# A change to a kernel

A Trainium2 kernel in raw Bass. Each change is traced through the code before it is run; then its result is given, and at the end why.

## The inputs

From the reference program:

~~~python
D_MODEL = 1024
BATCH = 1
SEQ = 256
DEPTH = 1
CHUNK = 64
Q_BLOCK = 128
EPS = 1e-6
FOX_HEADS = 4
FOX_DIM = 128
GDN_HEADS = 4
GDN_DK = 128
GDN_DV = 128
GDN_CONV = 4
SB_HEADS = 4
SB_DIM = 128
MEM_TOKENS = 256
MEM_HEADS = 4
MEM_DIM = 128
D_FF = 2816
FFN_CONV = 3
N_BRANCH = 3
FOX_W = FOX_HEADS * FOX_DIM
GDN_KW = GDN_HEADS * GDN_DK
GDN_VW = GDN_HEADS * GDN_DV
SB_W = SB_HEADS * SB_DIM
MEM_W = MEM_HEADS * MEM_DIM
IN_SPLITS = (
    FOX_W, FOX_W, FOX_W, FOX_HEADS,
    GDN_KW, GDN_KW, GDN_VW, GDN_HEADS, GDN_HEADS, GDN_VW,
    SB_W, SB_W, SB_W,
    N_BRANCH * D_MODEL,
)
N_IN = sum(IN_SPLITS)
RET_WIDTH = D_MODEL // 2
RET_HEADS = 4
RET_HEAD_DIM = RET_WIDTH // RET_HEADS
CONV_WIDTH = D_MODEL - RET_WIDTH
CONV_GROUPS = 8
CONV_K = 3
MIX_WIDTH = RET_WIDTH + CONV_WIDTH
IN_COLS = 4 * RET_WIDTH + 3 * CONV_WIDTH
CHUNK_2 = 128
ROPE_BASE = 10000.0
N_GROUPS = 8
EXPERTS_PER_GROUP = 8
N_EXPERTS = N_GROUPS * EXPERTS_PER_GROUP
TOP_K = 2
MOE_BLOCK = 128
def setup_inputs(seed=0):
    out = dict(first_inputs(seed))
    for name, value in second_inputs(seed + 1).items():
        if name != "x":
            out[name + "_2"] = value
    return out
def setup_inputs(seed=0):
    import zlib
    import numpy as np
    out = dict(_drawn_inputs(seed))
    spreads = {}
    factors = {'fox_qnorm': 5.192,
     'fox_knorm': 7.632,
     'gdn_onorm': 3.56,
     'gate_bias': 8.0,
     'norm_xq': 8.0,
     'norm_mem': 8.0,
     'mq_norm': 8.0,
     'mk_norm': 8.0,
     'ffn_conv_b': 4.565,
     'ret_gn_w_2': 5.577,
     'norm2_w_2': 3.207,
     'router_g_b_2': 8.0,
     'router_e_b_2': 8.0,
     'final_norm_w_2': 2.845}
    for name, (base, spread) in spreads.items():
        noise = np.random.default_rng([zlib.crc32(name.encode()), seed]).standard_normal(out[name].shape)
        drawn = base * np.exp(spread * noise) if base else spread * noise
        out[name] = __import__('jax').numpy.asarray(drawn.astype(out[name].dtype))
    for name, factor in factors.items():
        out[name] = (out[name] * factor).astype(out[name].dtype)
    return out
~~~

## The kernel

This version passes the check below. Parts that the changes do not touch are left out, as marked.

~~~python
from contextlib import ExitStack
import numpy as np
import concourse.bass as bass
from concourse import mybir
ALU = mybir.AluOpType
ACT = mybir.ActivationFunctionType
F32 = mybir.dt.float32
I32 = mybir.dt.int32
BF16 = mybir.dt.bfloat16
F32R = mybir.dt.float32r
AX = mybir.AxisListType.X
P = 128
T = 256
TT = T // P
D = 1024
DC = D // P
H = 4
CHUNK = 64
LEVELS = (1, 2, 4, 8, 16, 32)
FC = 2816 // P
E = 64
CAP = 32
GROUP = 4
NG = E // GROUP
MAXPASS = T // CAP
EPS = 1e-6
SCALE = P ** -0.5
NEG = -1e30
ROWS_W = 64 + H
SLOT = 4096
UNIT = 2048
RAW = 5
HIGH = 3
def columns(*parts):
    at, n = {}, 0
    for name, width in parts:
        at[name] = slice(n, n + width)
        n += width
    return at, n
C1, NC1 = columns(("ident", P), ("ones", 256), ("inv1024", P), ("eps", 1), ("before", P), ("slots", CAP),
                  ("first", E), ("steps", MAXPASS - 1),
                  ("inv128", P), ("tri", P), ("fox_mask", 384), ("sb_neg", 384), ("sb_mask", 384), ("chunk_mask", P),
                  ("levels", P * len(LEVELS)), ("sel", H * 256), ("negsel", H * P), ("reset", T))
C1_EARLY = C1["inv128"].start
C2, NC2 = columns(("rot", P), ("cosq", T), ("sinq", T), ("cosk", T), ("sink", T), ("decay", H * 384))
SM, NSM = columns(("norm_mix", DC), ("norm_xq", DC), ("norm_mem", DC), ("norm_ffn", DC), ("norm1", DC),
# ... lines 47 to 53 stand in the diff
UNITS += ["U0", "U1"]
for _j in range(FC // 2):
    UNITS += [f"U{_c}" for _c in (2 * _j + 2, 2 * _j + 3) if _c < FC] + [f"D{_j}"]
UNITS += [f"{_w}{_u}" for _w in ("q2", "k2", "v2", "gc2", "u2", "gb2", "g2", "o20", "o21") for _u in range(2)]
ORDER = {name: n for n, name in enumerate(UNITS)}
def program(nc, c1_in, c2_in, sm_in, rb_in, x_in, mem_in, dense_in, rows_w_in, router_w_in, final_w_in, experts_in, out):
    with ExitStack() as ctx:
        sems = {}
        def sem(name):
            if name not in sems:
                sems[name] = ctx.enter_context(nc.semaphore(name))
            return sems[name]
        WORDS = 57128
        arena_at = -(-nc.sbuf_base // 32) * 32
        arena = ctx.enter_context(nc.sbuf_tensor("arena", [P, WORDS], F32))
        psum = ctx.enter_context(nc.psum_tensor("psum", [P, 8, 512], F32))
        warm_out = ctx.enter_context(nc.sbuf_tensor("warm_out", [P, 16], F32))
        n_iter_i = ctx.enter_context(nc.sbuf_tensor("n_iter_i", [P, 1], I32))
        def half(v, w=T):
            return v.rearrange("p (a b) -> p a b", b=w)
        def placed(name, at, shape, dtype=F32):
            assert at + int(np.prod(shape)) <= WORDS, (name, at, shape)
            t = nc.alloc_sbuf_tensor_at(name, [P, *shape], dtype, offset=arena_at + 4 * at)
            return t[(slice(None),) * (1 + len(shape))]
        def rounded(name, at, *shape):
            return placed(name, at, shape, F32R)
        def carve(stage, at, *parts):
            tensors = {}
            for name, *shape in parts:
                tensors[name] = placed(f"{stage}_{name}", at, shape)
                at += int(np.prod(shape))
            return tensors, at
        A, FREE = carve("a", 0, ("gdn_qk", H, 2, T), ("gdn_v", H, T), ("kd", 2 * H, 2, P), ("k_in", 2 * H, P),
# ... lines 87 to 90 left out
        w_high = rounded("w_high", RING + RAW * UNIT, HIGH, UNIT)
        RINGS_END = RING + (RAW + HIGH) * UNIT
# ... lines 93 to 95 left out
        c1, sm, rb, x, h, sq = (B[k] for k in ("c1", "sm", "rb", "x", "h", "sq"))
        H_AT = LATE - 3 * DC * T
        h_high, h_low = rounded("h_high", H_AT, DC, T), rounded("h_low", H_AT + DC * T, DC, T)
        AB, _ = carve("a", LATE, ("t", 2 * H, P), ("u", 2 * H, P), ("fox_q", H, T), ("fox_k", H, T), ("fox_v", TT, 512),
                      ("sb_q", H, T), ("sb_k", H, T), ("sb_v", TT, 512), ("gz", H, T), ("v_in", 2 * H, P),
# ... lines 101 to 111 left out
        M_G = LATE + 4 * W4
        m_gained = rounded("m_gained_high", M_G, DC, T), rounded("m_gained_low", M_G + DC * T, DC, T)
# ... lines 114 to 151 left out
        class Banks:
# ... lines 153 to 166 left out
            def wait(self, eng, unit):
                n = self.units[unit]
                eng.wait_ge(*self.full(unit))
                return psum[:, self.banks[n % len(self.banks)], :]
            def release(self, eng, unit):
                eng.sem_inc(sem(f"{self.name}_empty{self.units[unit] % len(self.banks)}"), 1)
            def emptied(self, ins, unit):
                ins.then_inc(sem(f"{self.name}_empty{self.units[unit] % len(self.banks)}"), 1)
        proj = Banks("proj", (0, 1, 2, 3))
# ... lines 176 to 191 left out
        LAST = len(UNITS) - 1
        def place(name):
            return (ORDER[name] - LAST - 1) % RAW
        def loaded(name):
            n = place(name)
            return sem(f"unit_loaded{n}"), 16 * (1 + len([u for u in UNITS[:ORDER[name]] if place(u) == n]))
        def high(name):
            return w_high[:, ORDER[name] % HIGH, :]
        def low(name):
            return w_low[:, place(name), :]
        NORMS = ("mix", "mem", "xq", "ffn", "n1", "n2", "final")
# ... lines 203 to 206 left out
        GAINED = ("mix", "ffn", "n1")
# ... lines 208 to 214 left out
        def _(pe):
# ... lines 216 to 234 left out
            def unit(name, src=HI, ready=None, order=range(DC), by_chunk=False):
                w, seen = parts(name, DC), [0]
                ps = half(proj.fill(pe, name))
                for k, i in [(k, i) for k in order for i in range(2)] if by_chunk else [(k, i) for i in range(2) for k in order]:
                    chunk_ready(ready, k, seen)
                    last = product(ps[:, i, :], chunk_of(w, k, slice(i * P, (i + 1) * P)), chunk_of(src, k, slice(None)),
                                   k == order[0] and not (by_chunk and i), k == order[-1], skip_group_check=by_chunk)
                proj.filled(last, name)
                done[name] = proj.full(name)
# ... lines 244 to 256 left out
                for i in range(2):
                    n = 2 * (u % 2) + i
                    for k in range(H):
                        chunk_ready((ready, lambda k: k + 1) if u == 0 else None, k, seen)
                        last = product(ps[:, i, :], chunk_of(w, k, slice(n * P, (n + 1) * P)), chunk_of(src, k, slice(None)),
                                       k == 0, k == H - 1)
                proj.filled(last, f"{tile}{u}")
                done[name] = proj.full(f"{tile}{u}")
            def mean_square(name, first=0, last=DC):
                ps = aux.fill(pe, f"ms_{name}") if first == 0 else psum[:, 4 + aux.units[f"ms_{name}"] % 4, :]
                for k in range(first, last):
                    pe.wait_ge(sem("squares"), quarter(name, k // 2))
                    ins = mm(ps[:, 0:T], C("inv1024"), sq[:, k, :], start=(k == 0), stop=(k == DC - 1))
                if last == DC:
                    aux.filled(ins, f"ms_{name}")
            def head_sums(name, ready, src, width, weights="inv128", heads=range(H), counted=0):
                for hd in heads:
                    ps = aux.fill(pe, f"{name}{hd}")
                    pe.wait_ge(sem(ready), counted + hd + 1)
                    aux.filled(mm(ps[:, 0:width], C(weights, n=P), src(hd), start=True, stop=True), f"{name}{hd}")
            pe.wait_ge(sem("warm_ready"), 2)
            for _ in range(84):
                mm(psum[:, 7, 0:P], warm_zero, warm_zero, start=True, stop=True)
            ps = half(proj.fill(pe, "gq0"))
            w = [v.rearrange("p (k n) -> p k n", k=DC) for v in (high("gq0"), low("gq0"))]
            for k in range(DC):
                if k % 4 == 0:
                    pe.wait_ge(sem("w_low"), k // 4 + 1)
                pe.wait_ge(sem("gained_low"), gained("mix", k))
                for i in range(2):
                    last = product(ps[:, i, :], chunk_of(w, k, slice(i * P, (i + 1) * P)), chunk_of(m_gained, k, slice(None)),
                                   k == 0 and i == 0, k == DC - 1, skip_group_check=True)
            proj.filled(last, "gq0")
# ... lines 290 to 304 stand in the diff
            pe.wait_ge(sem("late_consts_loaded"), 16)
            pe.wait_ge(sem("gdn_rows"), 1)
            for unit_name, rows_of in (("tok", ((0, 64), (1, 64))), ("tok_beta", ((2, 32),))):
                ps = aux.fill(pe, unit_name)
                for t in range(TT):
                    for j, (row, base) in enumerate(rows_of):
                        o = (len(rows_of) * t + j) * H
                        last = mm(ps[:, o:o + H], A["rows"][base:base + H, row, t * P:(t + 1) * P],
                                  ident[base:base + H, base:base + H], start=True, stop=True)
                aux.filled(last, unit_name)
            for q in range(2):
                ps = half(aux.fill(pe, f"decay{q}"))
                for i in range(2):
                    hd = 2 * q + i
                    last = mm(ps[:, i, :], C("sel", H, hd * 256, P, 64), A["rows"][64:64 + H, 0, :], start=True, stop=True)
# ... lines 320 to 326 stand in the diff
                                       ("v", lambda hd: A["gdn_v"][:, hd, t * P:(t + 1) * P], "gdn_v")):
                    pe.wait_ge(sem(ready), H)
                    ps = aux.fill(pe, f"turn_{nm}{t}")
                    for hd in range(H):
                        last = nc.tensor.transpose(ps[:, hd * P:(hd + 1) * P], src(hd), ident)
                    aux.filled(last, f"turn_{nm}{t}")
            unit("sq1")
            for t in range(TT):
                for q in range(2):
                    ps = half(aux.fill(pe, f"kk{t}{q}"))
                    for i in range(2):
                        hd = 2 * q + i
                        tk = A["gdn_qk"][:, hd, :, t * P:(t + 1) * P]
                        last = mm(ps[:, i, :], tk[:, 1, :], tk, start=True, stop=True)
                    aux.filled(last, f"kk{t}{q}")
            def fox_scores(hd):
                ps = aux.fill(pe, f"fs{hd}")
                if hd == 0:
                    pe.wait_ge(sem("fox_c"), 1)
                pe.wait_ge(sem("fox_normed"), H + hd + 1)
                cs = A["rows"][0:H, 3, :]
                for t, (lo, n) in enumerate(((0, P), (P, T))):
                    o = ps[:, lo:lo + n]
                    mm(o, A["fox_q"][:, hd, t * P:(t + 1) * P], A["fox_k"][:, hd, 0:n], start=True, stop=False)
                    mm(o, C("negsel", H, hd * P, P), cs[:, 0:n], start=False, stop=False)
                    last = mm(o, cs[:, t * P:(t + 1) * P], C("sel", H, hd * 256, n), start=False, stop=True)
                aux.filled(last, f"fs{hd}")
            def fox_turn(hd):
                ps = aux.fill(pe, f"fpt{hd}")
                pe.wait_ge(sem("fox_p"), hd + 1)
                for j in range(3):
                    last = nc.tensor.transpose(ps[:, j * P:(j + 1) * P],
                                               A["s"][:, hd % 2, (0, 128, 256)[j]:(0, 128, 256)[j] + P], ident)
# ... lines 360 to 367 left out
            def sb_scores(hd):
                ps = aux.fill(pe, f"sz{hd}")
                if hd == 0:
                    pe.wait_ge(sem("sb_qkv"), 6)
                q, k = A["sb_q"][:, hd, :], A["sb_k"][:, hd, :]
# ... lines 373 to 461 left out
            for lv in range(len(LEVELS)):
# ... lines 463 to 466 left out
                elif lv < 3:
                    unit_tok(f"sv{lv - 1}")
# ... lines 469 to 732 left out
        def _(act):
            chain = [0]
            ac = nc.scalar.activation
            def link(ins):
                chain[0] += 1
                ins.then_inc(sem("act_chain"), 1)
                act.wait_ge(sem("act_chain"), chain[0])
# ... lines 740 to 744 left out
            def root(unit, out, n=T):
# ... lines 746 to 749 left out
                act.sem_inc(sem("root_ready"), 1)
# ... lines 751 to 762 left out
                    ac(dst[:, k, :], src[:, k, :], ACT.Copy, scale=S_(gain, k)).then_inc(sem("gained_high"), 1)
            w_next = [0]
            def ahead(name, n=HIGH):
                while w_next[0] <= min(ORDER[name] + n, LAST):
                    w = UNITS[w_next[0]]
                    act.wait_ge(*loaded(w))
                    if w_next[0] >= HIGH:
                        act.wait_ge(*done[UNITS[w_next[0] - HIGH]])
                    ac(high(w), raw[:, place(w), :], ACT.Copy).then_inc(sem("w_high"), 1)
                    w_next[0] += 1
            act.dma_start(sm, sm_in).then_inc(sem("small_loaded"), 16)
            act.wait_ge(sem("warm_ready"), 2)
            ac(warm_out[0:1, 0:1], warm_out[0:1, 15:16], ACT.Sqrt)
            warmed[0] += 1
            act.wait_ge(sem("small_loaded"), 16)
            def first_high(hf):
                c = slice(hf * UNIT // 2, (hf + 1) * UNIT // 2)
                act.wait_ge(sem("first_half_loaded") if hf == 0 else loaded(UNITS[0])[0], 16)
                ac(high(UNITS[0])[:, c], raw[:, place(UNITS[0]), c], ACT.Copy).then_inc(sem("w_high"), 1)
            for hf in range(2):
                act.wait_ge(sem(f"x_loaded{hf}"), 16)
                for k in range(hf * DC // 2, (hf + 1) * DC // 2):
                    ac(m_gained[0][:, k, :], x[:, k, :], ACT.Copy, scale=S_("norm_mix", k)).then_inc(sem("gained_high"), 1)
                first_high(hf)
            w_next[0] = 1
            squares("mix", x, lambda q: (sem(f"x_loaded{q // 2}"), 16))
            ahead(UNITS[0], 2)
            act.wait_ge(sem("consts_loaded"), 16)
            root("ms_mix", sq[:, 0, :])
            high_parts("mix", A["h"], h_high)
            cv = lambda ch, tap: S_("gdn_conv", 4 * ch + tap)
            def conv_dst(ch):
                return A["gdn_qk"][:, ch % H, ch // H, :] if ch < 2 * H else A["gdn_v"][:, ch % H, :]
# ... lines 796 to 801 stand in the diff
                        ps = half(proj.wait(act, f"{nm}{u}"))
                    for i in range(2):
# ... lines 804 to 809 stand in the diff
            ac(rw[0:H, 4, :], ps[0:H, 0:T], ACT.Abs, bias=S_("rows", 0, 0, H))
            ac(rw[64:64 + H, 4, :], ps[64:64 + H, 0:T], ACT.Abs, bias=S_("rows", 2, 64, H))
            link(ac(rw[32:32 + H, 2, :], ps[32:32 + H, 0:T], ACT.Sigmoid))
            ac(rw[0:H, 4, :], rw[0:H, 4, :], ACT.Exp, scale=-1.0)
            ac(A["st"][64:64 + H, 30:31], S_("rows", 1, 64, H), ACT.Exp)
            link(ac(rw[64:64 + H, 4, :], rw[64:64 + H, 4, :], ACT.Exp, scale=-1.0))
            ac(rw[0:H, 5, :], rw[0:H, 4, :], ACT.Ln, bias=1.0)
            ac(rw[64:64 + H, 5, :], rw[64:64 + H, 4, :], ACT.Ln, bias=1.0).then_inc(sem("rows_ln"), 1)
            for ch in range(3 * H):
                act.wait_ge(sem("gdn_conv"), ch + 1)
# ... lines 820 to 835 stand in the diff
            ahead("fq1")
            act.wait_ge(sem("gdn_tail"), 1)
            ac(rw[64:64 + H, 1, :], rw[64:64 + H, 1, :], ACT.Exp).then_inc(sem("gdn_rows"), 1)
            for u in range(2):
                ps = proj.wait(act, f"fq{u}")
                proj.emptied(ac(A["fox_q"][:, 2 * u:2 * u + 2, :], half(ps), ACT.Copy), f"fq{u}")
                ahead(f"fq{u}")
            ahead("fk0")
            act.wait_ge(sem("gdn_cols"), 1)
            ac(A["tok"][:, :, 12:16], A["tok"][:, :, 0:4], ACT.Exp).then_inc(sem("gdn_egc"), 1)
            for q in range(2):
                ps = aux.wait(act, f"decay{q}")
                ac(A["eg"][:, 2 * q:2 * q + 2, :], half(ps), ACT.Exp).then_inc(sem("gdn_eg"), 1)
            ahead("fk1")
            for un in range(2 * H):
                act.wait_ge(sem("gdn_expo"), un + 1)
                ac(A["t"][:, un, :], A["t"][:, un, :], ACT.Exp).then_inc(sem("gdn_dt"), 1)
            for u in range(2):
                ps = proj.wait(act, f"fk{u}")
                link(ac(A["fox_k"][:, 2 * u:2 * u + 2, :], half(ps), ACT.Copy))
                proj.release(act, f"fk{u}")
                ahead(f"fk{u}")
            act.wait_ge(sem("gdn_k"), H)
            for hd in range(H):
                ac(sq[:, hd, :], A["fox_q"][:, hd, :], ACT.Square).then_inc(sem("fox_sq"), 1)
            for hd in range(H):
                ac(sq[:, H + hd, :], A["fox_k"][:, hd, :], ACT.Square).then_inc(sem("fox_sq"), 1)
            for j, nm in enumerate("qk"):
                ahead(f"fv{j}")
                for hd in range(H):
                    root(f"fss_{nm}{hd}", sq[:, j * H + hd, :])
            for u in range(2):
                ps = half(proj.wait(act, f"fv{u}"))
                proj.emptied(ac(A["fox_v"][:, :, u * 256:(u + 1) * 256], ps, ACT.Copy), f"fv{u}")
                ahead(f"fv{u}")
            def sb_evac(u):
                nm = ("sq", "sk", "sv")[u // 2]
                ps = half(proj.wait(act, f"{nm}{u % 2}"))
                if nm == "sv":
                    link(ac(A["sb_v"][:, :, (u % 2) * 256:(u % 2 + 1) * 256], ps, ACT.Copy))
                else:
                    c = slice(2 * (u % 2), 2 * (u % 2) + 2)
                    link(ac(A["sb_q" if nm == "sq" else "sb_k"][:, c, :], ps, ACT.Copy, scale=SCALE if nm == "sq" else 1.0))
# ... lines 879 to 885 stand in the diff
                for hd in range(H):
                    un = t * H + hd
                    ac(A["k_in"][:, un, :], ps[:, hd * P:(hd + 1) * P], ACT.Copy, scale=A["tok"][:, t, 16 + hd:17 + hd])
                    last = ac(A["k_tail"][:, un, :], ps[:, hd * P:(hd + 1) * P], ACT.Copy,
                              scale=A["tok"][:, t, 4 + hd:5 + hd])
                aux.emptied(last, f"turn_k{t}")
                ps = aux.wait(act, f"turn_v{t}")
                for hd in range(H):
                    un = t * H + hd
                    last = ac(A["v_in"][:, un, :], ps[:, hd * P:(hd + 1) * P], ACT.Copy,
                              scale=A["tok"][:, t, 8 + hd:9 + hd])
                aux.emptied(last, f"turn_v{t}")
            sb_evac(1)
            sb_evac(2)
            def solve_evac(lv, t):
                ps = aux.wait(act, f"x{lv}{t}")
                if lv == 0:
                    act.wait_ge(sem("fox_normed"), 2 * H)
                for hd in range(H):
                    un = t * H + hd
                    last = ac(A["xx"][:, un, :], ps[:, hd * P:(hd + 1) * P], ACT.Copy,
                              scale=A["tok"][:, t, 8 + hd:9 + hd])
                link(last)
                aux.release(act, f"x{lv}{t}")
                act.sem_inc(sem("gdn_xx"), 1)
            def softmax_exp(buf, st, pre, hd, spans):
                act.wait_ge(sem(f"{pre}_max"), hd + 1)
                for t, (lo, n) in enumerate(spans):
                    last = ac(buf[:, hd % 2, lo:lo + n], buf[:, hd % 2, lo:lo + n], ACT.Exp,
                              bias=st[:, 8 * (hd % 2) + 2 + t:8 * (hd % 2) + 3 + t],
                              accum_out=st[:, 8 * (hd % 2) + 4 + t:8 * (hd % 2) + 5 + t])
                last.then_inc(sem(f"{pre}_exp"), 1)
            FSP = ((0, P), (P, T))
            def turned(name, hd, buf, n, done):
# ... lines 920 to 922 left out
                act.sem_inc(sem(done), 1)
# ... lines 924 to 935 left out
            for lv in range(len(LEVELS)):
                solve_evac(lv, 0)
                solve_evac(lv, 1)
                if lv < 3:
                    sb_evac(3 + lv)
                between()
                between()
            for t in range(TT):
# ... lines 944 to 947 left out
                act.sem_inc(sem("gdn_w"), 1)
# ... lines 949 to 962 left out
            def gates(b, hf, p):
# ... lines 964 to 975 left out
                act.sem_inc(sem("gate"), 1)
# ... lines 977 to 1008 left out
            def mem_keys(u):
# ... lines 1010 to 1013 left out
                act.sem_inc(sem("mem_sq_k"), 2)
# ... lines 1015 to 1022 left out
            for u in range(2):
# ... lines 1024 to 1027 left out
                act.sem_inc(sem("mem_sq_q"), 2)
                ahead(f"mq{u}")
            def mem_values(u):
                ps = half(proj.wait(act, f"mv{u}"))
                proj.emptied(ac(M["v"][:, :, u * 256:(u + 1) * 256], ps, ACT.Copy), f"mv{u}")
# ... lines 1033 to 1039 left out
            def mem_exp(hd):
# ... lines 1041 to 1048 left out
                act.sem_inc(sem("mem_exp"), 1)
# ... lines 1050 to 1068 left out
            def tap(c):
# ... lines 1070 to 1078 left out
                for g in range(2):
                    ch = g * FC + c
                    last = ac(F["y"][:, c % 3, g, :], ps[:, g, :], ACT.Identity, bias=S_("ffn_b", ch),
                              scale=S_("ffn_conv", 3 * ch + 2))
                last.then_inc(sem("ffn_tap"), 1)
                ahead(f"U{c}")
            def silu(c):
                act.wait_ge(sem("ffn_conv"), c + 1)
                ac(F["sa"][:, c % 3, :], F["y"][:, c % 3, 0, :], ACT.Silu).then_inc(sem("ffn_silu"), 1)
# ... lines 1088 to 1097 left out
            def turn_raw(nm, u):
# ... lines 1099 to 1101 left out
                act.sem_inc(sem("raw_qk"), 1)
# ... lines 1103 to 1112 left out
            for u in range(2):
# ... lines 1114 to 1116 left out
                act.sem_inc(sem("ret_v"), 1)
                ahead(f"v2{u}")
            def ret_out(hd):
# ... lines 1120 to 1124 left out
                act.sem_inc(sem("ret_o"), 1)
            for u in range(2):
# ... lines 1127 to 1129 left out
                act.sem_inc(sem("conv_gc"), 1)
# ... lines 1131 to 1143 left out
            for u in range(2):
                act.wait_ge(sem("conv_in"), u + 1)
                for i in range(2):
                    ch = 2 * u + i
                    last = ac(R["cat"][:, H + ch, :], R["gc"][:, ch, :], ACT.Copy, scale=S_("conv2", 3 * ch + 2))
# ... lines 1149 to 1151 left out
            for u in range(2):
# ... lines 1153 to 1155 left out
                act.sem_inc(sem("conv_gb"), 1)
                ahead(f"gb2{u}")
            for u in range(2):
                ps = proj.wait(act, f"g2{u}")
                link(ac(R["g"][:, 2 * u:2 * u + 2, :], half(ps), ACT.Silu))
                proj.release(act, f"g2{u}")
                act.sem_inc(sem("ret_g"), 1)
# ... lines 1163 to 1185 left out
            warm(ACT.Silu)
            act.wait_ge(sem("n_iter"), 1)
            n_iter = act.value_load(n_iter_i[0:1, 0:1], min_val=NG, max_val=NG * MAXPASS)
            with act.Fori(0, n_iter) as i:
                act.wait_ge(sem("xt_lo"), i + 1)
                ac(X["xt"][:, 0:4, :], half(psum[:, 4, :], P), ACT.Copy).then_inc(sem("xt_lo_kept"), 1)
                for j in range(GROUP):
                    q = i * GROUP + (j + 1)
                    act.wait_ge(sem("gate_up"), q)
                    ac(X["sil"], psum[:, GU_BANK[j % 2], 0:P], ACT.Silu).then_inc(sem("e_silu"), 1)
# ... lines 1196 to 1206 left out
        def _(dve):
            V = nc.vector
            chain = [0]
            def link(ins):
                chain[0] += 1
                ins.then_inc(sem("dve_chain"), 1)
                dve.wait_ge(sem("dve_chain"), chain[0])
# ... lines 1214 to 1218 left out
            def normalise(name, src, dst, gain, parts=None):
                rs = sq[:, 0, :]
                inverse_root(rs)
                def low_part(q):
                    c = slice(2 * q, 2 * q + 2)
                    dve.wait_ge(sem("input_high"), quarter(name, q))
                    V.tensor_tensor(parts[1][:, c, :], dst[:, c, :], parts[0][:, c, :].bitcast(F32),
                                    ALU.subtract).then_inc(sem("input_low"), 1)
                for k in range(DC):
                    last = V.scalar_tensor_tensor(dst[:, k, :], src[:, k, :], S_(gain, k), rs, ALU.mult, ALU.mult)
                    last.then_inc(sem("normed"), 1)
                    if parts and k >= 3 and k % 2:
                        low_part(k // 2 - 1)
                if parts:
                    low_part(DC // 2 - 1)
            def split(high_part, low_part, src):
                link(V.tensor_copy(high_part, src))
                return V.tensor_tensor(low_part, src, high_part.bitcast(F32), ALU.subtract)
            H_PARTS = (h_high, h_low)
            def gained_low(name, src, gain, parts, k):
                dve.wait_ge(sem("gained_high"), gained(name, k))
                V.scalar_tensor_tensor(parts[1][:, k, :], src[:, k, :], S_(gain, k), parts[0][:, k, :].bitcast(F32),
                                       ALU.mult, ALU.subtract).then_inc(sem("gained_low"), 1)
            def ffn_low(*ks):
                for k in ks:
                    gained_low("ffn", x, "norm_ffn", f_gained, k)
            def n1_low(*ks):
                for k in ks:
                    gained_low("n1", x, "norm1", r_gained, k)
            w_next = [0]
            def lows(name, n=0):
                while w_next[0] <= min(ORDER[name] + n, LAST):
                    w = UNITS[w_next[0]]
                    dve.wait_ge(sem("w_high"), w_next[0] + 2)
                    V.tensor_tensor(low(w), raw[:, place(w), :], high(w).bitcast(F32),
                                    ALU.subtract).then_inc(sem("w_low"), 1)
                    w_next[0] += 1
            V.memset(warm_zero, 0.0).then_inc(sem("warm_ready"), 1)
            V.memset(warm_out[0:1, :], 1.0).then_inc(sem("warm_ready"), 1)
            dve.wait_ge(sem("small_loaded"), 16)
            def first_low(hf):
                c = slice(hf * UNIT // 2, (hf + 1) * UNIT // 2)
                dve.wait_ge(sem("w_high"), hf + 1)
                V.tensor_tensor(low(UNITS[0])[:, c], raw[:, place(UNITS[0]), c], high(UNITS[0])[:, c].bitcast(F32),
                                ALU.subtract).then_inc(sem("w_low"), 1)
            for hf in range(2):
                dve.wait_ge(sem(f"x_loaded{hf}"), 16)
                for k in range(hf * DC // 2, (hf + 1) * DC // 2):
# ... lines 1267 to 1274 stand in the diff
            nu = 0
            for nm, first in (("gq", 0), ("gk", H), ("gv", 2 * H)):
                for u in range(2):
                    ps = half(proj.wait(dve, f"{nm}{u}"))
                    if nm == "gq":
                        scaled = A["fox_q"][:, 2 * u:2 * u + 2, :]
                        link(V.tensor_tensor(scaled, ps, sq[:, 0:1, :].broadcast_to([P, 2, T]), ALU.mult))
                        proj.release(dve, f"{nm}{u}")
                        dve.sem_inc(sem("up_scaled"), 1)
                        ps = scaled
                    nu += 1
                    dve.wait_ge(sem("gdn_tap"), nu)
                    for s in (1, 2, 3):
                        for i in range(2):
                            ch = first + 2 * u + i
                            o = conv_dst(ch)[:, s:T]
                            ins = V.scalar_tensor_tensor(o, ps[:, i, 0:T - s], S_("gdn_conv", 4 * ch + 3 - s), o,
                                                         ALU.mult, ALU.add)
                            if s == 3:
                                ins.then_inc(sem("gdn_conv"), 1)
                        if s < 3:
                            link(ins)
# ... lines 1297 to 1303 stand in the diff
            rw = A["rows"]
            V.tensor_scalar(rw[0:H, 4, :], ps[0:H, 0:T], S_("rows", 0, 0, H), 0.0, ALU.add, ALU.min)
            link(V.tensor_scalar(rw[64:64 + H, 4, :], ps[64:64 + H, 0:T], S_("rows", 2, 64, H), 0.0, ALU.add, ALU.max))
            V.tensor_tensor(rw[0:H, 4, :], rw[0:H, 4, :], rw[0:H, 5, :], ALU.subtract)
            link(V.tensor_tensor(rw[64:64 + H, 4, :], rw[64:64 + H, 4, :], rw[64:64 + H, 5, :], ALU.add))
            aux.emptied(V.tensor_tensor_scan(rw[0:H, 3, :], C("ones", H), rw[0:H, 4, :], 0.0, ALU.mult, ALU.add), "rows")
            link(V.tensor_scalar(rw[64:64 + H, 4, :], rw[64:64 + H, 4, :], A["st"][64:64 + H, 30:31], -1.0, ALU.mult, ALU.mult))
            dve.sem_inc(sem("fox_c"), 1)
            link(V.tensor_tensor_scan(rw[64:64 + H, 0, :], C("reset", H, base=64), rw[64:64 + H, 4, :], 0.0, ALU.mult, ALU.add))
            g4 = half(rw[64:64 + H, 0, :], CHUNK)
            V.tensor_tensor(half(rw[64:64 + H, 1, :], CHUNK),
                            g4[:, :, CHUNK - 1:CHUNK].broadcast_to([H, T // CHUNK, CHUNK]), g4,
                            ALU.subtract).then_inc(sem("gdn_tail"), 1)
            lows("fk1")
            for hd in range(H):
                if hd == 2:
                    lows("fv0")
                rs = sq[:, 2 * hd:2 * hd + 2, :]
                inverse_root(rs)
                V.scalar_tensor_tensor(A["gdn_qk"][:, hd, 0, :], A["gdn_qk"][:, hd, 0, :], SCALE, rs[:, 0, :],
                                       ALU.mult, ALU.mult)
                V.tensor_tensor(A["gdn_qk"][:, hd, 1, :], A["gdn_qk"][:, hd, 1, :], rs[:, 1, :],
                                ALU.mult).then_inc(sem("gdn_k"), 1)
            ps = aux.wait(dve, "tok")
            aux.emptied(V.tensor_copy(A["tok"][:, :, 0:8], half(ps[:, 0:16], 8)), "tok")
            ps = aux.wait(dve, "tok_beta")
            link(V.tensor_copy(A["tok"][:, :, 8:12], half(ps[:, 0:8], 4)))
            aux.release(dve, "tok_beta")
            dve.sem_inc(sem("gdn_cols"), 1)
            dve.wait_ge(sem("gdn_egc"), 1)
            V.tensor_tensor(A["tok"][:, :, 16:20], A["tok"][:, :, 8:12], A["tok"][:, :, 12:16],
                            ALU.mult).then_inc(sem("gdn_beg"), 1)
            lows("fv1")
# ... lines 1337 to 1355 left out
            def decayed(t):
                for q in range(2):
# ... lines 1358 to 1360 left out
                    for i in range(2):
                        hd = 2 * q + i
                        dt = A["t"][:, 2 * hd + t, :].rearrange("p (a b) -> p a b", a=1).broadcast_to([P, 2, P])
# ... lines 1364 to 1366 left out
            def lm(lv):
                m = C("levels", lo=lv * P, n=P).rearrange("p (a b) -> p a b", a=1).broadcast_to([P, 2 * H, P])
# ... lines 1369 to 1378 left out
            def solve_sub(lv, t, nm):
                ps = half(aux.wait(dve, f"{nm}{lv}{t}"), P)
                o = A[nm][:, t * H:(t + 1) * H, :]
                src = ident.rearrange("p (a b) -> p a b", a=1).broadcast_to([P, H, P]) if lv == 0 else o
                link(V.tensor_tensor(o, src, ps, ALU.subtract))
                aux.release(dve, f"{nm}{lv}{t}")
                dve.sem_inc(sem(f"gdn_{nm}"), 1)
# ... lines 1386 to 1406 left out
            def head_out(unit, hd, dst, done):
# ... lines 1408 to 1410 left out
                dve.sem_inc(sem(done), 1)
# ... lines 1412 to 1441 left out
            def state(n):
# ... lines 1443 to 1452 left out
                dve.sem_inc(sem("gdn_state"), 1)
            def vnew(n):
# ... lines 1455 to 1459 left out
                dve.sem_inc(sem("gdn_vnew"), 1)
# ... lines 1461 to 1466 left out
            def sb_masked(hd):
# ... lines 1468 to 1471 left out
                dve.sem_inc(sem("sb_s"), 1)
            ng = [0]
            def mix(b, hf, p):
# ... lines 1475 to 1491 left out
                dve.sem_inc(sem("gate_used"), 1)
                ng[0] += 1
            sbout = lambda hd: head_out("spv", hd, yc, "yc")
            state(0); lows("ga10"); sb_keep(0); lows("ga11"); sb_keep(1); mix("a", 0, 0); vnew(1); mix("a", 0, 1); sb_masked(0)
            state(1); sb_masked(1); lows("oa_1"); sbout(0); mix("a", 1, 0); lows("gc00"); sbout(1); vnew(2); mix("a", 1, 1)
# ... lines 1497 to 1499 left out
            mix("c", 0, 0); lows("gc11"); mix("c", 0, 1)
            for hd in range(H):
# ... lines 1502 to 1507 left out
                link(V.tensor_tensor(o, o, A["gz"][:, hd, :], ALU.mult))
                split(yb[0][:, hd, :], yb[1][:, hd, :], o).then_inc(sem("yb"), 1)
            mix("c", 1, 0); mix("c", 1, 1)
            lows("gb10")
            mix("b", 0, 0); lows("gb11"); mix("b", 0, 1); lows("ob_1")
            lows("out00"); mix("b", 1, 0); mix("b", 1, 1); lows("out10")
            def residual(names, n=0):
                for nm in names:
# ... lines 1516 to 1519 left out
                    dve.sem_inc(sem("x_added"), 1)
# ... lines 1521 to 1523 left out
            normalise("mem", M["mem"], M["mem"], "norm_mem", hm)
# ... lines 1525 to 1527 left out
            normalise("xq", x, M["mem"], "norm_xq", H_PARTS)
            lows("mv0")
            V.tensor_scalar(M["st"][:, 24:25], S_("mq"), SCALE, None, ALU.mult)
# ... lines 1531 to 1545 left out
            def mem_norm_p(hd):
# ... lines 1547 to 1550 left out
                V.tensor_tensor(o, o, st[:, 6:8].rearrange("p (a b) -> p a b", b=1).broadcast_to([P, TT, T]),
# ... lines 1552 to 1564 left out
            normalise("ffn", x, M["mem"], "norm_ffn", H_PARTS)
            def scaled(c):
                ps = half(proj.wait(dve, f"up{c}"))
                link(V.tensor_tensor(F["up"][:, c, :, :], ps, sq[:, 0:1, :].broadcast_to([P, 2, T]), ALU.mult))
                proj.release(dve, f"up{c}")
                dve.sem_inc(sem("up_scaled"), 1)
# ... lines 1571 to 1573 left out
            def taps(c):
                ps = half(proj.wait(dve, f"up{c}")) if c >= 2 else F["up"][:, c, :, :]
                dve.wait_ge(sem("ffn_tap"), c + 1)
                for s in (1, 2):
                    for g in range(2):
                        ch = g * FC + c
                        o = F["y"][:, c % 3, g, s:T]
                        last = V.scalar_tensor_tensor(o, ps[:, g, 0:T - s], S_("ffn_conv", 3 * ch + 2 - s), o,
# ... lines 1582 to 1585 left out
                dve.sem_inc(sem("ffn_conv"), 1)
# ... lines 1587 to 1592 left out
            for c in range(FC + 1):
# ... lines 1594 to 1597 left out
                if c < FC - 1:
                    lows(f"U{c}", HIGH)
# ... lines 1600 to 1602 left out
            for b in range(4):
# ... lines 1604 to 1607 left out
                dve.sem_inc(sem("x_added"), 1)
# ... lines 1609 to 1612 left out
            normalise("n1", x, R["cat"], "norm1", H_PARTS)
# ... lines 1614 to 1619 left out
            def rotary(nm):
                cos, sin = (R["c2"][:, C2[f"{f}{nm}"]].rearrange("p (a b) -> p a b", a=1).broadcast_to([P, 2, T])
                            for f in ("cos", "sin"))
                for q in range(2):
# ... lines 1624 to 1629 left out
                    dve.sem_inc(sem("ret_qk"), 1)
# ... lines 1631 to 1634 left out
            def ret_decay(hd):
# ... lines 1636 to 1641 left out
                dve.sem_inc(sem("ret_p"), 1)
# ... lines 1643 to 1647 left out
            def conv_in(u):
# ... lines 1649 to 1653 left out
                dve.sem_inc(sem("conv_in"), 1)
            conv_in(0)
            for hd in range(H):
# ... lines 1657 to 1660 left out
                dve.sem_inc(sem("ret_d"), 1)
# ... lines 1662 to 1664 left out
            for u in range(2):
                dve.wait_ge(sem("conv_tap"), u + 1)
                for s in (1, 2):
                    for i in range(2):
                        ch = 2 * u + i
                        o = R["cat"][:, H + ch, s:T]
                        last = V.scalar_tensor_tensor(o, R["gc"][:, ch, 0:T - s], S_("conv2", 3 * ch + 2 - s), o,
# ... lines 1672 to 1703 left out
            dve.sem_inc(sem("zeroed"), 1)
# ... lines 1705 to 1708 left out
            dve.sem_inc(sem("n2_factor"), 1)
# ... lines 1710 to 1716 left out
            dve.sem_inc(sem("group_max"), 1)
# ... lines 1718 to 1727 left out
            for t in range(TT):
                oh = X["one_g"][:, t, :].rearrange("p (a b) -> p a b", b=1).broadcast_to([P, 8, 8])
# ... lines 1730 to 1743 left out
            for t in range(TT):
                oh = X["one_g"][:, t, :].rearrange("p (a b) -> p a b", b=1).broadcast_to([P, 8, 8])
                ee = r[:, t, 56:64].rearrange("p (a b) -> p a b", a=1).broadcast_to([P, 8, 8])
# ... lines 1747 to 1757 left out
            dve.sem_inc(sem("ranked"), 1)
            def places(g0):
                for t in range(TT):
                    rk = X["rank"][:, t, bass.ds(g0, GROUP)]
                    last = V.tensor_tensor(half(X["s"][:, t, :], CAP),
                                           C("slots").rearrange("p (a b) -> p a b", a=1).broadcast_to([P, GROUP, CAP]),
                                           rk.rearrange("p (a b) -> p a b", b=1).broadcast_to([P, GROUP, CAP]),
                                           ALU.is_equal)
                last.then_inc(sem("placed"), 1)
            def gated(g0):
                for t in range(TT):
                    gt = X["gate"][:, t, bass.ds(g0, GROUP)]
                    s = X["s"][:, t, :].rearrange("p (a r c) -> p a r c", a=GROUP, r=1).broadcast_to([P, GROUP, 4, CAP])
                    last = V.tensor_tensor(X["sg"][:, t, :].rearrange("p (a r c) -> p a r c", a=GROUP, r=4), s,
                                           gt.rearrange("p (a r c) -> p a r c", r=1, c=1).broadcast_to([P, GROUP, 4, CAP]),
# ... lines 1773 to 1790 left out
            for t in range(TT):
                oh = X["one_g"][:, t, :].rearrange("p (a b) -> p a b", b=1).broadcast_to([P, 8, 8])
                ee = r[:, t, 40:48].rearrange("p (a b) -> p a b", a=1).broadcast_to([P, 8, 8])
# ... lines 1794 to 1823 left out
        def _(sp):
            for hf in range(2):
# ... lines 1826 to 1828 left out
                sp.dma_start(raw[:, place(UNITS[0]), c], dense_in[0][:, c]).then_inc(
                    sem("first_half_loaded") if hf == 0 else loaded(UNITS[0])[0], 16)
# ... lines 1831 to 1840 left out
            for n, name in enumerate(UNITS):
                if n >= RAW:
                    sp.wait_ge(*done[UNITS[n - RAW]])
# ... lines 1844 to 1866 left out
            sp.wait_ge(*done[UNITS[LAST - RAW + 2]])
            load_down(0, 0)
            sp.wait_ge(*done[UNITS[LAST]])
# ... lines 1870 to 1896 left out
def constants():
# ... lines 1898 to 1937 left out
    put(c2, C2, "cosq", cos * SCALE)
    put(c2, C2, "sinq", sin * SCALE)
# ... lines 1940 to 1949 left out
def kernel(**inputs):
# ... lines 1951 to 1962 left out
    for name, key in (("norm_mix", "norm_mix"), ("norm_xq", "norm_xq"), ("norm_mem", "norm_mem"), ("norm_ffn", "norm_ffn"),
# ... lines 1964 to 1976 left out
    for name, width in (("fq", 512), ("fk", 512), ("fv", 512), ("ff", 4), ("gq", 512), ("gk", 512), ("gv", 512), ("gb", 4),
                        ("ga", 4), ("gz", 512), ("sq", 512), ("sk", 512), ("sv", 512), ("gate", 3072)):
# ... lines 1979 to 1984 left out
    dense = np.empty((len(UNITS), P, UNIT), f32)
# ... lines 1986 to 1990 left out
    for name in ("gq", "gk", "gv", "gz", "fq", "fk", "fv", "sq", "sk", "sv"):
# ... lines 1992 to 2012 left out
    rb = np.ascontiguousarray(np.broadcast_to(
        np.concatenate([a["router_g_b_2"][0], a["router_e_b_2"][0].reshape(-1)])[None, :], (P, 72)))
    final_w = np.ascontiguousarray(np.broadcast_to(a["final_norm_w_2"].reshape(1, D), (P, D)).astype(f32))
# ... lines 2016 to 2036 left out
~~~

## The check

Each version is built for the chip and then run in the instruction-level simulator with its race detector on. The run must end, and the outputs must be finite and agree with the reference within bounds. A version can fail by a data race, a semaphore race, a deadlock, NaN or inf, wrong values, a read of memory that it has not written, or a refusal by the build. The simulator fills memory that was never written with NaN and refuses most reads of bytes that still belong to an earlier tile. The race detector takes semaphore waits and drains, with what follows from them, as order. Queue order serves between TensorE's matmuls and transposes, except in the row-tile case below; on another engine it does not order a compute instruction's write after an earlier compute instruction's read, whatever the distance. It also counts as data races, when nothing orders them, two engines on one PSUM bank and 32-partition quadrant, reads included; two matmuls from different row tiles of one tiling mode into one bank and quadrant; and two Pool instructions in which different Q7 cores both read or both write the same 16 partitions, the cores being counted from each operand's start partition. A wait on an engine's compute instruction covers its earlier compute instructions. Most reads of SBUF or PSUM bytes last written under another tensor's name are refused, padding included.

## Change 1, to the kernel above

~~~diff
--- before.py
+++ after.py
@@ -47,7 +47,8 @@
                   ("norm2", DC), ("final", DC), ("fox_q", 1), ("fox_k", 1), ("gdn_o", 1), ("mq", 1), ("mk", 1),
                   ("ret_gn", H), ("gate_b", 3 * DC), ("gdn_conv", 48), ("ffn_conv", 6 * FC), ("ffn_b", 2 * FC),
                   ("conv2", 12), ("rows", 3))
-UNITS = [f"{_w}{_u}" for _w in ("gq", "gk", "gv", "gz", "fq", "fk", "fv", "sq", "sk", "sv") for _u in range(2)]
+UNITS = ["gq0", "gq1", "sq0", "gk0", "gk1", "gz0", "gv0", "gz1", "gv1"]
+UNITS += [f"{_w}{_u}" for _w in ("fq", "fk", "fv", "sq", "sk", "sv") for _u in range(2) if f"{_w}{_u}" != "sq0"]
 for _b in "acb":
     UNITS += [f"g{_b}00", f"g{_b}01", f"o{_b}_0", f"g{_b}10", f"g{_b}11", f"o{_b}_1"]
 UNITS += [f"{_w}{_u}" for _w in ("out0", "out1", "mk", "mq", "mv", "mo_") for _u in range(2)]
@@ -290,15 +291,15 @@
             done["gq0"] = proj.full("gq0")
             pe.wait_ge(sem("consts_loaded"), 16)
             mean_square("mix")
-            unit("gq1", m_gained)
+            unit("gq1", m_gained); unit("sq0", m_gained)
             unit("gk0", HI, split_input("mix")); unit("gk1")
-            unit("gv0"); unit("gv1")
+            unit("gz0"); unit("gv0")
+            unit("gz1"); unit("gv1")
             pe.wait_ge(sem("rows_w_loaded"), 16)
             ps = aux.fill(pe, "rows")
             for k in range(DC):
                 last = mm(ps[0:ROWS_W, 0:T], A["rows_w"][:, k, :], A["h"][:, k, :], start=(k == 0), stop=(k == DC - 1))
             aux.filled(last, "rows")
-            unit("gz0"); unit("gz1")
             unit("fq0"); unit("fq1")
             head_sums("gss", "gdn_sq", lambda hd: sq[:, 2 * hd:2 * hd + 2, :].rearrange("p a b -> p (a b)"), 512, "ones")
             unit("fk0"); unit("fk1")
@@ -320,7 +321,6 @@
                 aux.filled(last, f"decay{q}")
             unit_tok("fv0"); unit_tok("fv1")
             head_sums("fss_q", "fox_sq", lambda hd: sq[:, hd, :], T)
-            unit("sq0")
             head_sums("fss_k", "fox_sq", lambda hd: sq[:, H + hd, :], T, counted=H)
             for t in range(TT):
                 for nm, src, ready in (("k", lambda hd: A["gdn_qk"][:, hd, 1, t * P:(t + 1) * P], "gdn_k"),
@@ -796,6 +796,7 @@
             for nm, first in (("gq", 0), ("gk", H), ("gv", 2 * H)):
                 for u in range(2):
                     if nm == "gq":
+                        ahead(f"gq{u}")
                         act.wait_ge(sem("up_scaled"), u + 1)
                         ps = A["fox_q"][:, 2 * u:2 * u + 2, :]
                     else:
@@ -804,6 +805,12 @@
                         ch = first + 2 * u + i
                         last = ac(conv_dst(ch), ps[:, i, :], ACT.Copy, scale=cv(ch, 3))
                     last.then_inc(sem("gdn_tap"), 1)
+                    if nm + str(u) in ("gk1", "gv0"):
+                        gz = int(nm == "gv")
+                        ahead(f"{nm}{u}")
+                        ps = proj.wait(act, f"gz{gz}")
+                        proj.emptied(ac(A["gz"][:, 2 * gz:2 * gz + 2, :], half(ps), ACT.Silu), f"gz{gz}")
+                        ahead(f"gz{gz}")
                     ahead(f"{nm}{u}")
             ps = aux.wait(act, "rows")
             rw = A["rows"]
@@ -820,16 +827,12 @@
                 ins = ac(conv_dst(ch), conv_dst(ch), ACT.Silu)
                 ins.then_inc(sem("gdn_silu" if ch < 2 * H else "gdn_v"), 1)
                 if ch in (2 * H - 1, 3 * H - 1):
-                    ahead(f"gz{ch // (3 * H - 1)}")
+                    ahead(f"fq{ch // (3 * H - 1)}")
             for hd in range(H):
                 act.wait_ge(sem("gdn_silu"), H + hd + 1)
                 if hd == 0:
                     act.wait_ge(sem("normed"), chunks("mix"))
                 ac(sq[:, 2 * hd:2 * hd + 2, :], A["gdn_qk"][:, hd, :, :], ACT.Square).then_inc(sem("gdn_sq"), 1)
-            for u in range(2):
-                ps = proj.wait(act, f"gz{u}")
-                proj.emptied(ac(A["gz"][:, 2 * u:2 * u + 2, :], half(ps), ACT.Silu), f"gz{u}")
-                ahead(f"gz{u}")
             ahead("fq0")
             for hd in range(H):
                 root(f"gss{hd}", sq[:, 2 * hd:2 * hd + 2, :], 512)
@@ -879,7 +882,6 @@
                 proj.release(act, f"{nm}{u % 2}")
                 act.sem_inc(sem("sb_qkv"), 1)
                 ahead(f"{nm}{u % 2}")
-            sb_evac(0)
             act.wait_ge(sem("gdn_beg"), 1)
             for t in range(TT):
                 ps = aux.wait(act, f"turn_k{t}")
@@ -1267,8 +1269,9 @@
                     gained_low("mix", x, "norm_mix", m_gained, k)
                 first_low(hf)
             w_next[0] = 1
+            lows("sq0")
+            normalise("mix", x, A["h"], "norm_mix", H_PARTS)
             lows("gk0")
-            normalise("mix", x, A["h"], "norm_mix", H_PARTS)
             V.tensor_scalar(A["st"][:, 24:25], S_("fox_q"), SCALE, None, ALU.mult)
             def conv_dst(ch):
                 return A["gdn_qk"][:, ch % H, ch // H, :] if ch < 2 * H else A["gdn_v"][:, ch % H, :]
@@ -1297,7 +1300,13 @@
                     dve.wait_ge(sem("gdn_conv"), 2 * nu)
                     if nm != "gq":
                         proj.release(dve, f"{nm}{u}")
-                    lows(f"{nm}{u}", HIGH)
+                    if nm + str(u) == "gq1":
+                        ps = half(proj.wait(dve, "sq0"))
+                        link(V.scalar_tensor_tensor(A["sb_q"][:, 0:2, :], ps, SCALE, sq[:, 0:1, :].broadcast_to([P, 2, T]),
+                                                    ALU.mult, ALU.mult))
+                        proj.release(dve, "sq0")
+                        dve.sem_inc(sem("sb_qkv"), 1)
+                    lows({"gq0": "gk1", "gq1": "gz0", "gk0": "gv0", "gk1": "gz1", "gv0": "gv1", "gv1": "fq1"}[f"{nm}{u}"])
             dve.wait_ge(sem("late_consts_loaded"), 16)
             ps = aux.wait(dve, "rows")
             dve.wait_ge(sem("rows_ln"), 1)
~~~

### Trace

1. Inventory, in diff order.
 - `UNITS`: `sq0` moves to index 2. The start is gq0 0, gq1 1, sq0 2, gk0 3, gk1 4, gz0 5, gv0 6, gz1 7, gv1 8, then fq0 9, fq1 10, fk0 11, fk1 12, fv0 13, fv1 14, sq1 15, sk0 16 and so on.
 - PE: sq0 is multiplied from `m_gained`; gz0 and gz1 interleave with gv; the rows product follows gv1; the old sq0 is gone.
 - ACT: an added `ahead(f"gq{u}")`; gz evacuations inside the tap loop; `ahead("fq0"/"fq1")` in the silu loop; the gz loop and `sb_evac(0)` are removed.
 - DVE: `lows("sq0")` before `normalise`, `lows("gk0")` after; sq0 is scaled into `A["sb_q"]` with one `sb_qkv` increment; a table of `lows` targets.

2. Counts. Twenty units stand before the gates in both versions (9 + 11), so every unit from sq1 on keeps its index, its raw slot, its high slot and its proj number. The PE fill order 0..14 equals the `UNITS` order. Proj banks: gq0, gk1, gv1, fk1 on 0; gq1, gz0, fq0, fv0 on 1; sq0, gv0, fq1, fv1 on 2; gk0, gz1, fk0, sq1 on 3.

3. Start of the weight pipeline. `first_high` raises `w_high` to 2, and unit n brings n+2. ACT `ahead(UNITS[0], 2)` rounds units 1 and 2 with no `done` wait. DVE `lows("sq0")` waits for 3 and 4, so it closes before `normalise`. Could `lows("gk0")` hang afterwards? It waits for `w_high` 5, that is unit 3, which the added `ahead("gq0")` issues before `act.wait_ge(sem("up_scaled"), 1)`. It needs `done["gq0"]`, whose inputs are ready. The added line closes the cycle.

4. Trip gq0: DVE scales, releases bank 0, waits for tap 1, convolves, then `lows("gk1")` waits for `w_high` 6. ACT at u=1 runs `ahead("gq1")`, which rounds unit 4 after `done["gq1"]`. PE gq1 needs only low 1. This precedes ACT's wait for `up_scaled` 2, so both proceed.

5. Trip gq1: DVE waits for sq0. PE runs sq0 on untouched bank 2 with low 2 already made. Then `lows("gz0")` waits for 7. ACT moves to gk0; PE gk0 has bank 3 fresh, low 3 and the split input from `normalise`. After the gk0 taps `ahead("gk0")` rounds units 5 and 6, needing done[2] and done[3]. None depends on the blocked DVE. It continues, and `lows("gv0")` (8) is met too.

6. Trip gk1: PE needs bank 0 (gq0 released) and low 4. ACT taps, `ahead("gk1")` rounds unit 7 after done[4], then waits for gz0: bank 1 was released at gq1, and low 5 exists from the gq1 trip. ACT writes gz[0:2], and `ahead("gz0")` rounds 8 after done[5]. DVE `lows("gz1")` wants 9 and gets it.

7. Trip gv0: bank 2 was released by DVE after sq0; low 6 exists. ACT taps, `ahead("gv0")` rounds unit 9, and waits for gz1: bank 3 was released at gk0, and low 7 comes from DVE's gk1 trip, which waits for gk1's product, tap 4 and `w_high` 9. Then `ahead("gz1")` rounds 10. DVE `lows("gv1")` wants 10, present. Trip gv1: bank 0 from gk1, low 8; `ahead("gv1")` rounds 11; `lows("fq1")` wants 12, present.

8. Next stretch. The silu loop's `ahead("fq0")` at ch 7 rounds 12 after done[9]; PE fq0 needs bank 1 (gz0 emptied) and low 9. `ahead("fq1")` at ch 11 rounds 13 after done[10]; fq1 needs bank 2 (gv0 released). fq1 precedes gss on PE, so ACT is not awaited through `gdn_sq`. DVE `lows("fk1")` wants 14 and `lows("fv0")` wants 15: both issued. `ahead("fk0")` rounds 14 after done[11]; fk0 sits on bank 3, emptied by gz1. `lows("fv1")` wants 16, met. `ahead("fk1")` rounds 15 (sq1), `ahead("fv0")` 16, `ahead("fv1")` 17, which is also where the removed `sb_evac(0)` left `w_next`.

9. Low part of sq1. PE asks for it before `kk`. The calls between `lows("fv1")` and there are left out; a call naming sq1 or later still reaches it, and one naming sq0 alone becomes empty. The old PE order needed sq1's low before `kk` as well.

10. Rings. SP loads n after done[n-5], and ACT overwrites a high slot after done[n-3]. A finished product implies its low was made, hence high and raw were read. Both hold for the new order, because PE consumes in index order.

11. Memory of the early `sb_q`. The printed carve puts t, u, fox_q, fox_k at 0..4095 from LATE, fox_v at 4096, sb_q at 5120, sb_k, sb_v, gz at 8192. W4 is not printed; if it is 1024, `m_gained` (4096 words) covers 4096..8191, so `sb_q[:, 0:2]` at 5120..5631 falls on `m_gained_high` chunks 4 and 5. Does the write race with PE's reads? gq0, gq1 and sq0 are all of them, in order, and `proj.wait(dve, "sq0")` follows the last. DVE's own earlier reads signalled `gained_low`, PE waited for those, and DVE waits for PE: ordered through semaphores, not by queue. ACT's writes are covered by `gained_high`. gz would lie outside `m_gained`. Where `rows_w` lies is left out.

12. Value and `sq`. sq0 from unnormalised gained x needs the factor in `sq[:, 0:1]`; `(ps * SCALE) * rs` replaces the ACT copy with scale SCALE. One PSUM input, one SBUF input, fp32 SBUF output: legal. `rs` survives until ACT's squares, which come after `gdn_conv` 12, a later DVE increment.

13. `sb_qkv`: one DVE increment plus five from ACT (sb_evac 1 to 5) makes 6. The printed wait is for 6, so it needs all of them; mixed order cannot satisfy it early. Release counts per proj bank are causally chained by the fills, although DVE and ACT alternate.

14. Bank sharing: ACT on gz0 (bank 1) runs beside DVE on gk1 (bank 0), and ACT on gz1 (bank 3) beside DVE on gv0 (bank 2). The Trainium skill's PSUM page makes two engines on one bank and quadrant a collision; these are different banks. Within a tap unit DVE waits for `gdn_tap` first.

15. gz is read much later by DVE (`A["gz"][:, hd, :]`); its writes now precede more ACT signals than before, so the old waits cover them. Host packing lines for `dense` are left out; the existence of `ORDER` suits packing by name.

16. Weighing: no cycle, race or missing write follows from printed lines. The riskiest access is the early `sb_q` write over `m_gained_high`, closed by `proj.wait(dve, "sq0")`. Residual doubt lies in the unseen `lows` calls, packing lines and placements. The forecast is that the version passes.

Verdict before the run: it passes the check (chance of passing: 83 in 100).

### Result

The version passed the check.

## Why change 1 passed

A near version deadlocked:

~~~text
DeadlockException: Deadlock detected!
simulate(): machine quiescent with 10 timeline(s) still parked — deadlock:
  Core 0: DVE waits for ACT, ACT waits for DVE.
  The program has branches, so an instruction said to be still to come may never run.
  Core 0: DVE is stuck at I-8071 (TensorTensor, kernel.py:1254): w_high (Sem200) is 4 and must be >= 5. ACT I-6637 (Activation, kernel.py:771) would add 1, but comes 3 instructions after I-6633, where ACT is stuck; 97 more instructions would add to it.
[cut]
~~~

From that version to this one:

~~~diff
--- before.py
+++ after.py
@@ -797,4 +797,5 @@
                 for u in range(2):
                     if nm == "gq":
+                        ahead(f"gq{u}")
                         act.wait_ge(sem("up_scaled"), u + 1)
                         ps = A["fox_q"][:, 2 * u:2 * u + 2, :]
~~~

The riskiest place is DVE's `lows("gk0")`, placed before the loop that raises `up_scaled`. The new `UNITS` puts gk0 at index 3, so `dve.wait_ge(sem("w_high"), w_next[0] + 2)` asks for 5. Before that point ACT has raised `w_high` to 4: two halves of gq0, then gq1 and sq0 through `ahead(UNITS[0], 2)`. In the old order gk0 was index 2 and 4 was enough.

The added `ahead(f"gq{u}")` rounds index 3 at u=0, before `act.wait_ge(sem("up_scaled"), u + 1)`. It needs only the loaded unit and `done["gq0"]`, neither of which depends on the blocked DVE work.

The near version lacks that line. Its message shows DVE at `w_high` 4, needing 5, with ACT's increment three instructions behind the one where ACT is stuck. ACT is likely held by `up_scaled` 1, which DVE raises only after `lows("gk0")`; the message does not name that semaphore. The deciding rule comes from the code: each engine issues its stream in program order, so an increment placed after a wait cannot help to satisfy it.

Later trips close as well: at gq1 DVE asks for 7, and `ahead("gk0")` rounds index 5 without further DVE work. The early `sb_q` write follows all printed reads of `m_gained` through `proj.wait(dve, "sq0")`.

On a chip. No chip run of this version is shown, and a pass in the simulator leaves that open.

The trace in hindsight. The forecast was right. Step 3 decided it: index 3 needs `w_high` 5, and the added `ahead` supplies it before the `up_scaled` wait; the near version's message shows exactly 4 against 5. Step 9 rested on left-out `lows` calls, step 11 assumed W4 is 1024 and could not place `rows_w`, and step 15 left the `dense` packing lines open. The passing run settles, for the simulator, that sq1's low part arrives, that no overlap races, and that the packing agrees with the new order.

To carry over. When a unit order is changed in a pipeline where one engine rounds ahead and another waits on the count, recompute each wait from the new index and check that its increment is issued before the rounding engine's next wait for something that the waiting engine raises only after that wait of its own.
